# Two-layer conditioned trunk: state-space mixer, forget-gate attention and squared-ReLU MLPs

A Trainium2 kernel in Tile, and a series of changes to it. Each change is traced through the code, then its result is given.

The kernel keeps the residual h of 256 tokens by 2048 features in SBUF, with features on partitions, and normalizes and modulates it into U as a rounded part and a remainder. Weight blocks arrive through raw on the sync queue, are split into hi and lo by ScalarE and VectorE, and are multiplied on TensorE into the PSUM pool psA. Layer 0 runs a state-space mixer over eight groups, layer 1 runs forget-gate attention over sixteen heads, and each is followed by an MLP in four chunks. The modulation vectors come from ada_block, whose calls are interleaved with the weight loads. Waits follow from the recorded accesses to each tile, and a slot passes to a later tile of its tag once every access to the earlier one has ended.

## The inputs

The reference program's inputs, by name, type and shape:

~~~text
x: float32 [1, 256, 2048]
c: float32 [1, 2048]
norm_mix: float32 [2, 2048]
norm_mlp: float32 [2, 2048]
w_ada: float32 [2, 2048, 12288]
b_ada: float32 [2, 12288]
w_up: float32 [2, 2048, 8192]
w_down: float32 [2, 8192, 2048]
ssd_w_in: float32 [1, 2048, 10304]
ssd_conv_w: float32 [1, 4, 6144]
ssd_conv_b: float32 [1, 6144]
ssd_dt_bias: float32 [1, 64]
ssd_A_log: float32 [1, 64]
ssd_D: float32 [1, 64]
ssd_gnorm: float32 [1, 4096]
ssd_w_out: float32 [1, 4096, 2048]
fox_w_in: float32 [1, 2048, 6160]
fox_b_f: float32 [1, 16]
fox_w_out: float32 [1, 2048, 2048]
final_norm: float32 [2048]
~~~

## The kernel

This version passes the check below.

~~~python
from contextlib import ExitStack
import concourse.bass as bass
import concourse.tile as tile
from concourse import mybir
from concourse._compat import with_exitstack
F32 = mybir.dt.float32
F32R = mybir.dt.float32r
I32 = mybir.dt.int32
AF = mybir.ActivationFunctionType
ALU = mybir.AluOpType
AX = mybir.AxisListType
PSUM = bass.MemoryType.PSUM
P = 128
T = 256
D = 2048
KT = 16
FF = 8192
DI = 4096
G = 8
EPS = 1e-6
STEPS = (4, 4, 4, 4)
C_NMIX, C_NMLP, C_FIN, C_BADA = 0, 32, 64, 80
C_CW, C_CB, C_GN = 272, 464, 512
C_DTB, C_ALOG, C_DSK, C_BF = 544, 608, 672, 736
C_N = 752
K_ID, K_TRI, K_LOW, K_I2, K_QM = 0, 128, 256, 384, 448
K_N = 576
@with_exitstack
def hybrid_trunk(ctx: ExitStack, tc: tile.TileContext, xT, c, cols, consts, wada, wz, wdt, wx, wo,
                 up, down, wf, wv, wqk, wfo, outT):
    nc = tc.nc
    pool = lambda name, bufs, **kw: ctx.enter_context(tc.tile_pool(name=name, bufs=bufs, **kw))
    const = pool("const", 1)
    raw = pool("raw", 3)
    hl = pool("hl", 2)
    act = pool("act", 12)
    tmp = pool("tmp", 2)
    xq = pool("xq", 2)
    sm = pool("sm", 2)
    psA = pool("psA", 4, space=PSUM)
    psY = pool("psY", 2, space=PSUM)
    psS = pool("psS", 2, space=PSUM)
    mm = nc.tensor.matmul
    V, S, Q = nc.vector, nc.scalar, nc.gpsimd
    h = const.tile([P, KT, T], F32, name="h")
    U = const.tile([P, KT, 2 * T], F32R, name="U")
    cond = const.tile([P, D], F32, name="cond")
    cc = const.tile([P, C_N], F32, name="cc")
    kk = const.tile([P, K_N], F32, name="kk")
    nc.sync.dma_start(out=h, in_=xT)
    nc.scalar.dma_start(out=cond, in_=c.partition_broadcast(P))
    nc.scalar.dma_start(out=cc, in_=cols)
    nc.scalar.dma_start(out=kk, in_=consts)
    S.activation(out=cond, in_=cond, func=AF.Silu)
    ident = kk[:, K_ID:K_ID + P]
    tri = kk[:, K_TRI:K_TRI + P]
    low = kk[:, K_LOW:K_LOW + P]
    qmask = kk[:, K_QM:K_QM + P]
    sel = const.tile([P, 64], F32R, name="sel")
    V.tensor_copy(out=sel, in_=kk[:, K_I2:K_I2 + 64])
    ones = const.tile([P, P], F32, name="ones")
    V.memset(ones, 1.0)
    mods = [const.tile([P, 96], F32, name=f"mod{i}") for i in range(2)]
    s1s = [const.tile([P, 32], F32, name=f"s1{i}") for i in range(2)]
    sqa = const.tile([P, T], F32, name="sqa")
    rcol = const.tile([P, 8], F32, name="rcol")
    def ada_block(l, fb):
        w = raw.tile([P, 4096], F32, name="w")
        nc.sync.dma_start(out=w, in_=wada[l, fb])
        for j in range(2):
            col = mods[l][:, 2 * fb + j:2 * fb + j + 1]
            V.scalar_tensor_tensor(out=w[:, j * D:(j + 1) * D], in0=w[:, j * D:(j + 1) * D], scalar=1.0, in1=cond,
                                   op0=ALU.mult, op1=ALU.mult, accum_out=col)
        cs = slice(2 * fb, 2 * fb + 2)
        V.tensor_tensor(out=mods[l][:, cs], in0=mods[l][:, cs], in1=cc[:, C_BADA + 96 * l + 2 * fb:C_BADA + 96 * l + 2 * fb + 2],
                        op=ALU.add)
        sec, b = fb // 8, fb % 8
        if sec in (1, 4):
            n0 = (C_NMIX if sec == 1 else C_NMLP) + 16 * l + 2 * b
            o0 = (0 if sec == 1 else 16) + 2 * b
            V.scalar_tensor_tensor(out=s1s[l][:, o0:o0 + 2], in0=mods[l][:, cs], scalar=1.0, in1=cc[:, n0:n0 + 2],
                                   op0=ALU.add, op1=ALU.mult)
    ada_queue = [(0, fb) for fb in range(16, 48)]
    for sec in (0, 1, 2, 3, 4, 5):
        ada_queue += [(1, sec * 8 + b) for b in range(8)]
    ada_done = [0]
    pace = [0]
    def pump(n=1):
        for _ in range(n):
            if ada_done[0] < len(ada_queue):
                ada_block(*ada_queue[ada_done[0]])
                ada_done[0] += 1
    def need(l, sec):
        i = ada_queue.index((l, sec * 8 + 7))
        while ada_done[0] <= i:
            pump()
    def load(src):
        pace[0] += 1
        if pace[0] % 2 == 0:
            pump()
        w = raw.tile([P, 4096], F32, name="w")
        nc.sync.dma_start(out=w, in_=src)
        return w
    def split(wv, n):
        hi = hl.tile([P, n], F32R, name="hi", padded_shape=[P, 1024]) if n != 1024 else hl.tile([P, n], F32R, name="hi")
        lo = hl.tile([P, n], F32R, name="lo", padded_shape=[P, 1024]) if n != 1024 else hl.tile([P, n], F32R, name="lo")
        S.copy(out=hi, in_=wv)
        V.tensor_tensor(out=lo, in0=wv, in1=hi.bitcast(F32), op=ALU.subtract)
        return hi, lo
    def wstat(src, rhs, evac, nk=KT):
        w = load(src)
        for pr in range(KT // nk):
            pt = [psA.tile([P, 2 * T], F32, name="pt") for _ in range(2)]
            for kt in range(nk):
                k = kt % 4
                if k == 0:
                    o = (pr * nk + kt) * 256
                    hi, lo = split(w[:, o:o + 1024], 1024)
                r = rhs(kt)
                for f in range(2):
                    o = k * 256 + f * P
                    mm(pt[f], hi[:, o:o + P], r, start=(kt == 0), stop=False, skip_group_check=True)
                    mm(pt[f][:, T:], lo[:, o:o + P], r[:, 0:T], start=False, stop=(kt == nk - 1), skip_group_check=True)
            for f in range(2):
                evac(2 * pr + f, pt[f])
    def xstat(hi, lo, w0, n, kt, pts, first, last):
        for tt in range(2):
            uh = U[:, kt, tt * P:(tt + 1) * P]
            ul = U[:, kt, T + tt * P:T + (tt + 1) * P]
            mm(pts[tt], uh, hi[:, w0:w0 + n], start=first[tt], stop=False, skip_group_check=True)
            mm(pts[tt], uh, lo[:, w0:w0 + n], start=False, stop=False, skip_group_check=True)
            mm(pts[tt], ul, hi[:, w0:w0 + n], start=False, stop=last, skip_group_check=True)
    def rsqrt(dst, v, n):
        g = sm.tile([P, n], I32, name="rs_g", padded_shape=[P, 2])
        t = sm.tile([P, n], F32, name="rs_t", padded_shape=[P, 2])
        V.tensor_scalar(out=g, in0=v.bitcast(I32), scalar1=1, scalar2=None, op0=ALU.logical_shift_right)
        V.tensor_scalar(out=dst.bitcast(I32), in0=g, scalar1=-1, scalar2=0x5F3759DF, op0=ALU.mult, op1=ALU.add)
        for _ in range(4):
            V.tensor_tensor(out=t, in0=dst, in1=dst, op=ALU.mult)
            V.tensor_tensor(out=t, in0=t, in1=v, op=ALU.mult)
            V.tensor_scalar(out=t, in0=t, scalar1=-0.5, scalar2=1.5, op0=ALU.mult, op1=ALU.add)
            V.tensor_tensor(out=dst, in0=dst, in1=t, op=ALU.mult)
    def square_acc(ft):
        if ft == 0:
            S.activation(out=sqa, in_=h[:, ft, :], func=AF.Square)
        else:
            sq = tmp.tile([P, T], F32, name="sq")
            S.activation(out=sq, in_=h[:, ft, :], func=AF.Square)
            Q.tensor_tensor(out=sqa, in0=sqa, in1=sq, op=ALU.add)
    def norm_bc():
        ss = psS.tile([P, T], F32, name="s")
        for tt in range(2):
            mm(ss[:, tt:tt + 1], sqa[:, tt * P:(tt + 1) * P], ones[:, 0:1], start=True, stop=True)
        v = sm.tile([P, 2], F32, name="nv")
        V.tensor_scalar(out=v, in0=ss[:, 0:2], scalar1=1.0 / D, scalar2=EPS, op0=ALU.mult, op1=ALU.add)
        r = sm.tile([P, 2], F32, name="nr")
        rsqrt(r, v, 2)
        dg = tmp.tile([P, T], F32, name="sq")
        bc = psS.tile([P, T], F32, name="s")
        for tt in range(2):
            V.tensor_scalar(out=dg[:, tt * P:(tt + 1) * P], in0=ident, scalar1=r[:, tt:tt + 1], scalar2=None, op0=ALU.mult)
        mm(bc, ones, dg, start=True, stop=True)
        rb = tmp.tile([P, T], F32, name="rb", bufs=1)
        S.copy(out=rb, in_=bc)
        return rb
    def make_u(rb, kt, s1, sh):
        t = tmp.tile([P, T], F32, name="t", bufs=3)
        V.tensor_tensor(out=t, in0=h[:, kt, :], in1=rb, op=ALU.mult)
        u = tmp.tile([P, T], F32, name="u")
        S.activation(out=u, in_=t, func=AF.Identity, scale=s1, bias=sh)
        S.copy(out=U[:, kt, 0:T], in_=u)
        V.tensor_tensor(out=U[:, kt, T:], in0=u, in1=U[:, kt, 0:T].bitcast(F32), op=ALU.subtract)
    def modulate(l, sec):
        need(l, sec + 1)
        rb = norm_bc()
        for kt in range(KT):
            make_u(rb, kt, s1s[l][:, (0 if sec == 0 else 16) + kt:(0 if sec == 0 else 16) + kt + 1],
                   mods[l][:, sec * 16 + kt:sec * 16 + kt + 1])
    def full(dst, pt):
        t = tmp.tile([P, T], F32, name="t", bufs=3)
        S.copy(out=t, in_=pt[:, T:])
        V.tensor_tensor(out=dst, in0=pt[:, 0:T], in1=t, op=ALU.add)
    def residual(l, sec, ft, pt, last):
        g = mods[l][:, sec * 16 + ft:sec * 16 + ft + 1]
        t = tmp.tile([P, T], F32, name="t", bufs=3)
        S.activation(out=t, in_=pt[:, T:], func=AF.Identity, scale=g)
        Q.tensor_tensor(out=h[:, ft, :], in0=h[:, ft, :], in1=t, op=ALU.add)
        V.scalar_tensor_tensor(out=h[:, ft, :], in0=pt[:, 0:T], scalar=g, in1=h[:, ft, :], op0=ALU.mult, op1=ALU.add)
        if last:
            square_acc(ft)
    def softplus(x, n, sign):
        a = sm.tile([P, n], F32, name="sp_a", padded_shape=[P, 128], bufs=1)
        b = sm.tile([P, n], F32, name="sp_b", padded_shape=[P, 128], bufs=1)
        q = sm.tile([P, n], F32, name="sp_q", padded_shape=[P, 128], bufs=1)
        V.scalar_tensor_tensor(out=a, in0=x, scalar=-1.0, in1=x, op0=ALU.mult, op1=ALU.max)
        S.activation(out=a, in_=a, func=AF.Exp, scale=-1.0)
        V.tensor_scalar(out=b, in0=a, scalar1=2.0, scalar2=None, op0=ALU.add)
        V.reciprocal(out=b, in_=b)
        V.tensor_tensor(out=a, in0=a, in1=b, op=ALU.mult)
        V.tensor_tensor(out=b, in0=a, in1=a, op=ALU.mult)
        V.tensor_scalar(out=q, in0=b, scalar1=1.0 / 19.0, scalar2=None, op0=ALU.mult)
        for k in range(8, 0, -1):
            V.scalar_tensor_tensor(out=q, in0=q, scalar=1.0 / (2 * k + 1), in1=b, op0=ALU.add, op1=ALU.mult)
        V.scalar_tensor_tensor(out=q, in0=q, scalar=1.0, in1=a, op0=ALU.add, op1=ALU.mult)
        V.tensor_scalar(out=x, in0=x, scalar1=float(sign), scalar2=0.0, op0=ALU.mult, op1=ALU.max)
        V.scalar_tensor_tensor(out=x, in0=q, scalar=2.0, in1=x, op0=ALU.mult, op1=ALU.add)
    def rows(dup, carry):
        ps = psS.tile([P, T], F32, name="s")
        mm(ps[:, 0:P], dup[:, 0, :], tri, start=True, stop=True)
        if carry:
            mm(ps[:, P:], dup[:, 0, :], ones, start=True, stop=False)
        mm(ps[:, P:], dup[:, 1, :], tri, start=not carry, stop=True)
        r = tmp.tile([P, T], F32R, name="rows", bufs=1)
        S.copy(out=r, in_=ps)
        V.tensor_tensor(out=r[64:128, :], in0=ps[64:128, :], in1=r[64:128, :].bitcast(F32), op=ALU.subtract)
        return r
    def mlp(l):
        modulate(l, 3)
        for ch in range(4):
            acts = []
            def up_evac(f, pt):
                s = tmp.tile([P, T], F32, name="u")
                full(s, pt)
                a = tmp.tile([P, T], F32, name="sq")
                V.scalar_tensor_tensor(out=a, in0=s, scalar=0.0, in1=s, op0=ALU.max, op1=ALU.mult)
                d = acts[-1][:, f, :]
                S.copy(out=d[:, 0:T], in_=a)
                V.tensor_tensor(out=d[:, T:], in0=a, in1=d[:, 0:T].bitcast(F32), op=ALU.subtract)
            for fb in range(8):
                acts.append(act.tile([P, 2, 2 * T], F32R, name="a4"))
                wstat(up[l, ch, fb], lambda kt: U[:, kt, :], up_evac)
            if ch == 0:
                need(l, 5)
            for fb in range(8):
                wstat(down[l, ch, fb], lambda kt: acts[kt // 2][:, kt % 2, :],
                      lambda f, pt: residual(l, 5, 2 * fb + f, pt, ch == 3))
    for ft in range(KT):
        square_acc(ft)
    rb = norm_bc()
    zt = [act.tile([P, 2, 512], F32, name="a4") for _ in range(G)]
    k0 = 0
    for st, nk in enumerate(STEPS):
        for b in range(k0 // 2, (k0 + nk) // 2):
            ada_block(0, b)
            ada_block(0, 8 + b)
        for kt in range(k0, k0 + nk):
            make_u(rb, kt, s1s[0][:, kt:kt + 1], mods[0][:, kt:kt + 1])
        gw = 8 // nk
        for gp in range(8 // gw):
            w = raw.tile([P, 4096], F32, name="w")
            nc.sync.dma_start(out=w, in_=wz[st * 4 + gp])
            for j in range(gw):
                g = gp * gw + j
                pts = [psA.tile([P, 512], F32, name="pt") for _ in range(2)]
                for k2 in range(nk // 2):
                    o = (j * nk + 2 * k2) * 512
                    hi, lo = split(w[:, o:o + 1024], 1024)
                    for k in range(2):
                        i = 2 * k2 + k
                        xstat(hi, lo, k * 512, 512, k0 + i, pts, (i == 0, i == 0), i == nk - 1)
                for tt in range(2):
                    d = zt[g][:, tt, :]
                    if st == 0:
                        S.copy(out=d, in_=pts[tt])
                    else:
                        V.tensor_tensor(out=d, in0=pts[tt], in1=d, op=ALU.add)
                    if k0 + nk == KT:
                        S.activation(out=d, in_=d, func=AF.Silu)
        k0 += nk
    def narrow(src, n):
        w = raw.tile([P, KT * n], F32, name="w", padded_shape=[P, 4096])
        nc.sync.dma_start(out=w, in_=src)
        hi, lo = split(w, KT * n)
        pt = psA.tile([P, 512], F32, name="pt")
        for kt in range(KT):
            xstat(hi, lo, kt * n, n, kt, [pt[:, 0:n], pt[:, n:2 * n]], (kt == 0, False), kt == KT - 1)
        return pt[:, 0:2 * n].rearrange("p (a n) -> p a n", a=2)
    pdt = narrow(wdt, 64)
    dt = const.tile([P, 2, 64], F32, name="dt")
    for tt in range(2):
        V.tensor_tensor(out=dt[:, tt, :], in0=pdt[:, tt, :], in1=cc[:, C_DTB:C_DTB + 64], op=ALU.add)
    softplus(dt.rearrange("p a n -> p (a n)"), 128, 1)
    Arow = sm.tile([P, 64], F32, name="Arow", bufs=1)
    S.activation(out=Arow, in_=cc[:, C_ALOG:C_ALOG + 64], func=AF.Exp)
    da = tmp.tile([P, 2, P], F32, name="u")
    for tt in range(2):
        for j in range(2):
            V.scalar_tensor_tensor(out=da[:, tt, j * 64:(j + 1) * 64], in0=Arow, scalar=-1.0, in1=dt[:, tt, :],
                                   op0=ALU.mult, op1=ALU.mult)
    arow = rows(da, False)
    pc = psS.tile([P, T], F32, name="s")
    for tt in range(2):
        mm(pc[:, tt * 64:(tt + 1) * 64], tri, da[:, tt, 0:64], start=True, stop=True)
    mm(pc[:, 128:192], low, da[:, 0, 0:64], start=True, stop=True)
    acol = const.tile([P, 192], F32, name="acol")
    S.copy(out=acol, in_=pc[:, 0:192])
    zacts = []
    for g in range(G):
        xc = [None] * 6
        fts = (32 + g, 40 + g, 4 * g, 4 * g + 1, 4 * g + 2, 4 * g + 3)
        def conv_evac(i, pt):
            ft = fts[i]
            xp = tmp.tile([P, T + 4], F32, name="xp")
            V.memset(xp[:, 0:4], 0.0)
            full(xp[:, 4:], pt)
            y = xq.tile([P, T], F32, name="xa" if i > 1 else "bc", bufs=2)
            w = lambda j: cc[:, C_CW + 4 * ft + j:C_CW + 4 * ft + j + 1]
            V.tensor_scalar(out=y, in0=xp[:, 4:], scalar1=w(3), scalar2=cc[:, C_CB + ft:C_CB + ft + 1], op0=ALU.mult, op1=ALU.add)
            for j in range(3):
                V.scalar_tensor_tensor(out=y, in0=xp[:, j + 1:j + 1 + T], scalar=w(j), in1=y, op0=ALU.mult, op1=ALU.add)
            S.activation(out=y, in_=y, func=AF.Silu)
            xc[i] = y
        xt = xq.tile([P, 2, 512], F32, name="xt", bufs=1)
        def x_tok(b):
            px = psS.tile([P, 2, 2 * P], F32, name="s")
            for f in range(2):
                for tt in range(2):
                    nc.tensor.transpose(out=px[:, tt, f * P:(f + 1) * P], in_=xc[2 * b + f][:, tt * P:(tt + 1) * P],
                                        identity=ident)
            S.copy(out=xt[:, :, (b - 1) * 256:b * 256], in_=px)
        for b in range(3):
            wstat(wx[g, b], lambda kt: U[:, kt, :], lambda f, pt: conv_evac(2 * b + f, pt))
            if b == 0:
                Sm = xq.tile([P, 3, P], F32, name="Sm")
                sc = psS.tile([P, 3, P], F32, name="s")
                mm(sc[:, 0:2, :].rearrange("p a t -> p (a t)"), xc[0][:, 0:P], xc[1], start=True, stop=True)
                mm(sc[:, 2, :], xc[0][:, P:], xc[1][:, P:], start=True, stop=True)
                V.tensor_tensor(out=Sm[:, 0, :], in0=sc[:, 0, :], in1=tri, op=ALU.mult)
                S.copy(out=Sm[:, 1, :], in_=sc[:, 1, :])
                V.tensor_tensor(out=Sm[:, 2, :], in0=sc[:, 2, :], in1=tri, op=ALU.mult)
            else:
                x_tok(b)
        py = [psY.tile([P, 512], F32, name="py") for _ in range(2)]
        for jp in range(4):
            bc = psS.tile([P, 2, T], F32, name="s")
            e = xq.tile([P, 2, 3, P], F32, name="e")
            for i in range(2):
                hd = 8 * g + 2 * jp + i
                mm(bc[:, i, :], sel[:, hd:hd + 1].to_broadcast([P, P]), arow, start=True, stop=True)
            for i in range(2):
                hd = 8 * g + 2 * jp + i
                for tt in range(2):
                    V.tensor_scalar(out=e[:, i, 2 * tt, :], in0=bc[:, i, tt * P:(tt + 1) * P],
                                    scalar1=acol[:, 64 * tt + hd:64 * tt + hd + 1], scalar2=0.0, op0=ALU.subtract, op1=ALU.min)
                S.activation(out=e[:, i, 1, :], in_=bc[:, i, P:], func=AF.Exp, bias=acol[:, 128 + hd:129 + hd])
                S.activation(out=e[:, i, 0::2, :], in_=e[:, i, 0::2, :], func=AF.Exp)
                V.scalar_tensor_tensor(out=e[:, i, 0:2, :], in0=e[:, i, 0:2, :], scalar=dt[:, 0, hd:hd + 1], in1=Sm[:, 0:2, :],
                                       op0=ALU.mult, op1=ALU.mult)
                V.scalar_tensor_tensor(out=e[:, i, 2, :], in0=e[:, i, 2, :], scalar=dt[:, 1, hd:hd + 1], in1=Sm[:, 2, :],
                                       op0=ALU.mult, op1=ALU.mult)
                j = 2 * jp + i
                cs = slice(64 * j, 64 * j + 64)
                mm(py[0][:, cs], e[:, i, 0, :], xt[:, 0, cs], start=(j == 0), stop=True, skip_group_check=True)
                mm(py[1][:, cs], e[:, i, 1, :], xt[:, 0, cs], start=(j == 0), stop=False, skip_group_check=True)
                mm(py[1][:, cs], e[:, i, 2, :], xt[:, 1, cs], start=False, stop=True, skip_group_check=True)
        sv = sm.tile([P, 2], F32, name="gv")
        for tt in range(2):
            xh = xt[:, tt, :].rearrange("p (a n) -> p a n", a=8)
            V.tensor_tensor(out=xh, in0=xh, in1=cc[:, C_DSK + 8 * g:C_DSK + 8 * g + 8].unsqueeze(2).to_broadcast([P, 8, 64]),
                            op=ALU.mult)
            V.tensor_tensor(out=xt[:, tt, :], in0=py[tt], in1=xt[:, tt, :], op=ALU.add)
            V.tensor_tensor(out=xt[:, tt, :], in0=xt[:, tt, :], in1=zt[g][:, tt, :], op=ALU.mult)
            S.activation(out=zt[g][:, tt, :], in_=xt[:, tt, :], func=AF.Square, accum_out=sv[:, tt:tt + 1])
        V.tensor_scalar(out=sv, in0=sv, scalar1=1.0 / 512, scalar2=EPS, op0=ALU.mult, op1=ALU.add)
        rg = sm.tile([P, 2], F32, name="gr")
        rsqrt(rg, sv, 2)
        for tt in range(2):
            V.tensor_scalar(out=xt[:, tt, :], in0=xt[:, tt, :], scalar1=rg[:, tt:tt + 1], scalar2=None, op0=ALU.mult)
        for i in range(2):
            zacts.append(act.tile([P, 2, 2 * T], F32R, name="a4"))
            pz = psS.tile([P, 2, T], F32, name="s")
            for f in range(2):
                for tt in range(2):
                    nc.tensor.transpose(out=pz[:, f, tt * P:(tt + 1) * P], in_=xt[:, tt, (2 * i + f) * P:(2 * i + f + 1) * P],
                                        identity=ident)
            for f in range(2):
                d = zacts[-1][:, f, :]
                gn = cc[:, C_GN + 4 * g + 2 * i + f:C_GN + 4 * g + 2 * i + f + 1]
                S.activation(out=d[:, 0:T], in_=pz[:, f, :], func=AF.Copy, scale=gn)
                V.scalar_tensor_tensor(out=d[:, T:], in0=pz[:, f, :], scalar=gn, in1=d[:, 0:T].bitcast(F32),
                                       op0=ALU.mult, op1=ALU.subtract)
        if g % 2 == 1:
            qr = g // 2
            need(0, 2)
            ya = zacts
            zacts = []
            for fb in range(4):
                wstat(wo[qr, fb], lambda kt: ya[kt // 2][:, kt % 2, :],
                      lambda f, pt: residual(0, 2, 4 * fb + f, pt, qr == 3), 8)
    mlp(0)
    modulate(1, 0)
    pf = narrow(wf, 16)
    lf = sm.tile([P, 2, 16], F32, name="lf", bufs=1)
    for tt in range(2):
        V.tensor_tensor(out=lf[:, tt, :], in0=pf[:, tt, :], in1=cc[:, C_BF:C_BF + 16], op=ALU.add)
    softplus(lf.rearrange("p a n -> p (a n)"), 32, -1)
    dup = tmp.tile([P, 2, P], F32, name="u")
    V.memset(dup, 0.0)
    for j in range(2):
        V.tensor_copy(out=dup[:, :, 64 * j:64 * j + 16], in_=lf)
    crow = rows(dup, True)
    pc = psS.tile([P, T], F32, name="s")
    mm(pc[:, 0:16], tri, lf[:, 0, :], start=True, stop=True)
    mm(pc[:, 16:32], ones, lf[:, 0, :], start=True, stop=False)
    mm(pc[:, 16:32], tri, lf[:, 1, :], start=False, stop=True)
    ccol = const.tile([P, 32], F32, name="ccol")
    S.activation(out=ccol, in_=pc[:, 0:32], func=AF.Copy, scale=-1.0)
    vt = [act.tile([P, 2, 512], F32, name="a4") for _ in range(4)]
    for nb in range(4):
        pts = [psA.tile([P, 512], F32, name="pt") for _ in range(2)]
        for kh in range(2):
            w = load(wv[nb, kh])
            for s in range(4):
                hi, lo = split(w[:, s * 1024:(s + 1) * 1024], 1024)
                for k in range(2):
                    kt = kh * 8 + s * 2 + k
                    xstat(hi, lo, k * 512, 512, kt, pts, (kt == 0, kt == 0), kt == 15)
        for tt in range(2):
            S.copy(out=vt[nb][:, tt, :], in_=pts[tt])
    oacts = []
    for hp in range(8):
        qk = [None] * 4
        def qk_evac(i, pt):
            y = xq.tile([P, T], F32, name="bc" if i < 2 else "xa", bufs=2)
            if i < 2:
                t = tmp.tile([P, T], F32, name="t", bufs=3)
                S.activation(out=t, in_=pt[:, T:], func=AF.Copy, scale=float(P) ** -0.5)
                V.scalar_tensor_tensor(out=y, in0=pt[:, 0:T], scalar=float(P) ** -0.5, in1=t, op0=ALU.mult, op1=ALU.add)
            else:
                full(y, pt)
            qk[i] = y
        for b in range(2):
            wstat(wqk[hp, b], lambda kt: U[:, kt, :], lambda f, pt: qk_evac(2 * b + f, pt))
        oacts.append(act.tile([P, 2, 2 * T], F32R, name="a4"))
        for f in range(2):
            hd = 2 * hp + f
            q, k = qk[f], qk[2 + f]
            pb = psS.tile([P, T], F32, name="s")
            mm(pb, sel[:, hd:hd + 1].to_broadcast([P, P]), crow, start=True, stop=True)
            ck = tmp.tile([P, T], F32, name="u")
            S.copy(out=ck, in_=pb)
            cm = tmp.tile([P, 2, P], F32, name="sq")
            V.tensor_tensor(out=cm, in0=ck.rearrange("p (a t) -> p a t", a=2), in1=qmask.unsqueeze(1).to_broadcast([P, 2, P]),
                            op=ALU.add)
            pq = psS.tile([P, 3 * P], F32, name="s")
            mm(pq[:, 0:P], q[:, 0:P], k[:, 0:P], start=True, stop=True)
            mm(pq[:, P:], q[:, P:], k, start=True, stop=True)
            e = xq.tile([P, 3 * P], F32, name="e", padded_shape=[P, 6 * P])
            s2 = sm.tile([P, 2], F32, name="gv")
            m2 = sm.tile([P, 2], F32, name="gr")
            for o, tt, bias in ((0, 0, cm[:, 0, :]), (P, 1, ck[:, 0:P]), (2 * P, 1, cm[:, 1, :])):
                V.scalar_tensor_tensor(out=e[:, o:o + P], in0=pq[:, o:o + P], scalar=ccol[:, 16 * tt + hd:16 * tt + hd + 1],
                                       in1=bias, op0=ALU.add, op1=ALU.add)
            for b, sl in ((0, slice(0, P)), (1, slice(P, 3 * P))):
                V.tensor_reduce(out=m2[:, b:b + 1], in_=e[:, sl], axis=AX.X, op=ALU.max, negate=True)
                S.activation(out=e[:, sl], in_=e[:, sl], func=AF.Exp, bias=m2[:, b:b + 1], accum_out=s2[:, b:b + 1])
            V.reciprocal(out=s2, in_=s2)
            for b, sl in ((0, slice(0, P)), (1, slice(P, 3 * P))):
                V.tensor_scalar(out=e[:, sl], in0=e[:, sl], scalar1=s2[:, b:b + 1], scalar2=None, op0=ALU.mult)
            pT = xq.tile([P, 3, P], F32, name="Sm")
            pp = psY.tile([P, 3, P], F32, name="py")
            for i in range(3):
                nc.tensor.transpose(out=pp[:, i, :], in_=e[:, i * P:(i + 1) * P], identity=ident)
            S.copy(out=pT, in_=pp)
            po = psY.tile([P, T], F32, name="py")
            vs = [vt[hd // 4][:, tt, (hd % 4) * P:(hd % 4 + 1) * P] for tt in range(2)]
            mm(po, vs[0], pT[:, 0:2, :].rearrange("p a t -> p (a t)"), start=True, stop=False, skip_group_check=True)
            mm(po[:, P:], vs[1], pT[:, 2, :], start=False, stop=True, skip_group_check=True)
            d = oacts[-1][:, f, :]
            S.copy(out=d[:, 0:T], in_=po)
            V.tensor_tensor(out=d[:, T:], in0=po, in1=d[:, 0:T].bitcast(F32), op=ALU.subtract)
    need(1, 2)
    for fb in range(8):
        wstat(wfo[fb], lambda kt: oacts[kt // 2][:, kt % 2, :], lambda f, pt: residual(1, 2, 2 * fb + f, pt, True))
    mlp(1)
    rb = norm_bc()
    for b in range(4):
        ot = act.tile([P, 4, T], F32, name="a4")
        for j in range(4):
            ft = 4 * b + j
            V.scalar_tensor_tensor(out=ot[:, j, :], in0=h[:, ft, :], scalar=cc[:, C_FIN + ft:C_FIN + ft + 1], in1=rb,
                                   op0=ALU.mult, op1=ALU.mult)
        nc.sync.dma_start(out=outT[:, 4 * b:4 * b + 4, :], in_=ot)
def kernel(x, c, norm_mix, norm_mlp, w_ada, b_ada, w_up, w_down, ssd_w_in, ssd_conv_w, ssd_conv_b, ssd_dt_bias,
           ssd_A_log, ssd_D, ssd_gnorm, ssd_w_out, fox_w_in, fox_b_f, fox_w_out, final_norm):
    import numpy as np
    import concourse.bacc as bacc
    from concourse.bass_utils import run_bass_kernel_spmd
    x, c, norm_mix, norm_mlp, w_ada, b_ada, w_up, w_down, ssd_w_in, ssd_conv_w, ssd_conv_b, ssd_dt_bias, ssd_A_log, \
        ssd_D, ssd_gnorm, ssd_w_out, fox_w_in, fox_b_f, fox_w_out, final_norm = map(np.asarray, (
            x, c, norm_mix, norm_mlp, w_ada, b_ada, w_up, w_down, ssd_w_in, ssd_conv_w, ssd_conv_b, ssd_dt_bias, ssd_A_log,
            ssd_D, ssd_gnorm, ssd_w_out, fox_w_in, fox_b_f, fox_w_out, final_norm))
    def stat(w):
        n = w.shape[1] // 256
        return w.reshape(KT, P, n, 256).transpose(2, 1, 0, 3).reshape(n, P, 4096)
    def colz(v):
        return v.reshape(-1, P).T
    def row(v):
        return np.broadcast_to(v.reshape(1, -1), (P, v.size))
    w_in = ssd_w_in[0]
    wz = w_in[:, :DI].reshape(4, 4, P, 4, 2, 512).transpose(0, 3, 2, 4, 1, 5).reshape(16, P, 4096)
    wxb = w_in[:, DI:DI + 6144]
    sect = []
    for g in range(G):
        sect += [wxb[:, DI + g * P:DI + (g + 1) * P], wxb[:, DI + 1024 + g * P:DI + 1024 + (g + 1) * P],
                 wxb[:, 512 * g:512 * (g + 1)]]
    wx = stat(np.concatenate(sect, 1)).reshape(G, 3, P, 4096)
    wdt = w_in[:, DI + 6144:].reshape(KT, P, 64).transpose(1, 0, 2).reshape(P, KT * 64)
    wo = ssd_w_out[0].reshape(4, 8, P, 4, 2, 256).transpose(0, 3, 2, 4, 1, 5).reshape(4, 4, P, 4096)
    upb = np.stack([stat(w_up[l]).reshape(4, 8, P, 4096) for l in range(2)])
    downb = np.stack([np.stack([stat(w_down[l][i * D:(i + 1) * D]) for i in range(4)]) for l in range(2)])
    fw = fox_w_in[0]
    sect = []
    for i in range(8):
        sect += [fw[:, 256 * i:256 * (i + 1)], fw[:, D + 256 * i:D + 256 * (i + 1)]]
    wqk = stat(np.concatenate(sect, 1)).reshape(8, 2, P, 4096)
    wv = fw[:, 2 * D:3 * D].reshape(2, 8, P, 4, 512).transpose(3, 0, 2, 1, 4).reshape(4, 2, P, 4096)
    wf = fw[:, 3 * D:].reshape(KT, P, 16).transpose(1, 0, 2).reshape(P, KT * 16)
    wfo = stat(fox_w_out[0])
    wada = w_ada.transpose(0, 2, 1).reshape(2, 48, 2, P, D).transpose(0, 1, 3, 2, 4).reshape(2, 48, P, 2 * D)
    cw = ssd_conv_w[0].reshape(4, 48, P).transpose(2, 1, 0).reshape(P, 192)
    cols = np.concatenate([colz(norm_mix), colz(norm_mlp), colz(final_norm), colz(b_ada), cw, colz(ssd_conv_b),
                           colz(ssd_gnorm), row(ssd_dt_bias), row(ssd_A_log), row(ssd_D), row(fox_b_f)], 1)
    i = np.arange(P)
    consts = np.concatenate([np.eye(P), i[:, None] <= i[None, :], i[:, None] > i[None, :],
                             (i[:, None] % 64) == np.arange(64)[None, :],
                             np.where(i[:, None] >= i[None, :], 0.0, -1e30)], 1).astype(np.float32)
    xT = x[0].T.reshape(KT, P, T).transpose(1, 0, 2)
    ins = {"xT": xT, "c": c[0], "cols": cols, "consts": consts, "wada": wada, "wz": wz, "wdt": wdt, "wx": wx, "wo": wo,
           "up": upb, "down": downb, "wf": wf, "wv": wv, "wqk": wqk, "wfo": wfo}
    nc = bacc.Bacc("TRN2", target_bir_lowering=False, num_devices=1)
    arrays, args = {}, []
    for name, a in ins.items():
        a = np.ascontiguousarray(a)
        arrays[f"in_{name}"] = a
        args.append(nc.dram_tensor(f"in_{name}", a.shape, mybir.dt.from_np(a.dtype), kind="ExternalInput").ap())
    args.append(nc.dram_tensor("out_0", (P, KT, T), F32, kind="ExternalOutput").ap())
    with tile.TileContext(nc) as tc:
        hybrid_trunk(tc, *args)
    r = run_bass_kernel_spmd(nc, [arrays], core_ids=[0])
    o = r.results[0]["out_0"]
    return np.ascontiguousarray(o.transpose(1, 0, 2).reshape(D, T).T)[None]
~~~

## The check

Each version is built for the chip and then run in the instruction-level simulator with its race detector on. The run must end, and the outputs must be finite and agree with the reference within bounds. A version can fail by a data race (a PSUM bank conflict among them), a semaphore race, a deadlock, NaN or inf, wrong values, a read of memory that it has not written, or a refusal by the build. The simulator fills memory that was never written with NaN and refuses most reads of bytes that still belong to an earlier tile. Tile gives a tile its slot at its first write; tiles of one tag take their slots in the order in which the code first writes them, while other ready work may be reordered; a deadlock over slots is found when the kernel is built.

## Change 1, to the kernel above

~~~diff
--- before.py
+++ after.py
@@ -39,7 +39,7 @@
     sm = pool("sm", 2)
     psA = pool("psA", 4, space=PSUM)
     psY = pool("psY", 2, space=PSUM)
-    psS = pool("psS", 2, space=PSUM)
+    psS = pool("psS", 4, space=PSUM)
     mm = nc.tensor.matmul
     V, S, Q = nc.vector, nc.scalar, nc.gpsimd
     h = const.tile([P, KT, T], F32, name="h")
~~~

The change raises the buffer count of the PSUM pool psS from two to four, leaving psA at four and psY at two. Two things are to be checked: whether every tile of tag s still fits the one bank that its slot occupies, and whether the slots of psA, psY and psS together fit the eight PSUM banks of a partition.

The largest tiles of tag `s` are `px`, declared `[P, 2, 2 * P]`, and `bc` and `pz`, declared `[P, 2, T]`. Each holds 512 fp32 values, which is 2048 bytes per partition. `sc` and `pq` hold 1536 bytes and the `[P, T]` tiles hold 1024. A slot takes the size of its tag's largest tile, padded to a bank. The Trainium skill, page "PSUM — Partial Sum Buffer", gives a bank as 2 KiB, so one slot is one bank and every tile fits it.

The same page counts eight banks per partition. `psA = pool("psA", 4, space=PSUM)` carries only tag `pt`, whose tiles are 512 fp32 wide, and takes four banks. `psY = pool("psY", 2, space=PSUM)` carries only `py` and takes two. All three pools are entered into the same `ExitStack` and stay open together, so they cannot share banks.

Six banks are taken when `psS` is placed, and two remain. Its single tag with four slots needs four. The sum is ten banks against eight, and `psS` cannot be allocated.

Verdict: the build refuses it.

Result: the version was refused by the build.

~~~text
ValueError: Not enough space for pool "psS" with 8 kb per partition, max_allocated=0 in MemoryType.PSUM. There was 2 banks left
  Pool allocated at kernel.py:32
  line 539, in kernel: hybrid_trunk(tc, *args)
~~~

## Change 2, to the kernel above

~~~diff
--- before.py
+++ after.py
@@ -405,8 +405,9 @@
     mm(pc[:, 16:32], tri, lf[:, 1, :], start=False, stop=True)
     ccol = const.tile([P, 32], F32, name="ccol")
     S.activation(out=ccol, in_=pc[:, 0:32], func=AF.Copy, scale=-1.0)
-    vt = [act.tile([P, 2, 512], F32, name="a4") for _ in range(4)]
-    for nb in range(4):
+    vt = [None] * 4
+    def values(nb):
+        vt[nb] = act.tile([P, 2, 512], F32, name="a4")
         pts = [psA.tile([P, 512], F32, name="pt") for _ in range(2)]
         for kh in range(2):
             w = load(wv[nb, kh])
@@ -419,6 +420,9 @@
             S.copy(out=vt[nb][:, tt, :], in_=pts[tt])
     oacts = []
     for hp in range(8):
+        if hp % 4 == 0:
+            values(hp // 2)
+            values(hp // 2 + 1)
         qk = [None] * 4
         def qk_evac(i, pt):
             y = xq.tile([P, T], F32, name="bc" if i < 2 else "xa", bufs=2)
~~~

The change moves the projection of the four vt tiles into a function values, called for two tiles before hp 0 and two before hp 4. Two things are to be checked: whether vt[hd // 4] has been written before each head reads it, and whether the a4 tiles, in their new order of first writes, always find a free slot among the twelve of act.

Head `hd = 2 * hp + f` reads `vt[hd // 4]`, and `hd // 4` equals `hp // 2`. Iterations 0 to 3 therefore read `vt[0]` and `vt[1]`, and iterations 4 to 7 read `vt[2]` and `vt[3]`. The calls at `hp` 0 project tiles 0 and 1, and those at `hp` 4 project tiles 2 and 3, ahead of that iteration's heads. Each call fills both `tt` halves through `S.copy(out=vt[nb][:, tt, :], in_=pts[tt])`. The later calls read `U` as `modulate(1, 0)` left it, since its next writer is the `modulate(l, 3)` of `mlp(1)`.

The a4 tiles are first written in the order `vt[0]`, `vt[1]`, four `oacts`, `vt[2]`, `vt[3]`, four `oacts`. That is 4 + 8 = 12 tiles, so they fit twelve slots even with none released. The slots they inherit belong to `acts` of `mlp(0)`, whose last readers are `down` matmuls that need no later a4 tile. The `acts` of `mlp(1)` wait for heads, `wfo` matmuls and the `down` matmuls of earlier chunks, all of which stand earlier. Every wait points backwards.

Verdict: it passes the check.

Result: the version passed the check.

## Change 3, to the kernel above

~~~diff
--- before.py
+++ after.py
@@ -282,7 +282,7 @@
     softplus(dt.rearrange("p a n -> p (a n)"), 128, 1)
     Arow = sm.tile([P, 64], F32, name="Arow", bufs=1)
     S.activation(out=Arow, in_=cc[:, C_ALOG:C_ALOG + 64], func=AF.Exp)
-    da = tmp.tile([P, 2, P], F32, name="u")
+    da = sm.tile([P, 2, P], F32, name="da", bufs=1)
     for tt in range(2):
         for j in range(2):
             V.scalar_tensor_tensor(out=da[:, tt, j * 64:(j + 1) * 64], in0=Arow, scalar=-1.0, in1=dt[:, tt, :],
@@ -394,7 +394,7 @@
     for tt in range(2):
         V.tensor_tensor(out=lf[:, tt, :], in0=pf[:, tt, :], in1=cc[:, C_BF:C_BF + 16], op=ALU.add)
     softplus(lf.rearrange("p a n -> p (a n)"), 32, -1)
-    dup = tmp.tile([P, 2, P], F32, name="u")
+    dup = sm.tile([P, 2, P], F32, name="da", bufs=1)
     V.memset(dup, 0.0)
     for j in range(2):
         V.tensor_copy(out=dup[:, :, 64 * j:64 * j + 16], in_=lf)
~~~

The change takes da and dup out of tag u of tmp and gives them a single-buffered tag da in sm. Two things are to be checked: whether all reads of da by rows and the pc matmuls end before dup takes its slot, and whether SBUF has room per partition for the added tag beside every other pool.

`da` is read by the two `tri` matmuls in `rows(da, False)`, by two `pc` matmuls on `da[:, tt, 0:64]`, and by the one with `low`. All five stand before the loop over `g`. `dup` is first written by `V.memset(dup, 0.0)`, after `mlp(0)`, and nothing reads `da` from there on. One slot serves both tiles in turn.

The bytes per partition ahead of `sm` are 66912 for `const`, 49152 for `raw`, 16384 for `hl`, 49152 for `act`, 11328 for `tmp` and 17408 for `xq`, together 210336. Tag `u` still serves `make_u`, `up_evac` and `ck`, so `tmp` does not shrink. The Trainium skill, page "SBUF — State Buffer", gives about 208 KiB usable, or about 212992 bytes, which leaves about 2656.

In `sm`, the three `sp_` tags take 1536 bytes, `Arow` 256, `lf` 128, and six double-buffered small tags, each slot rounded up to 32 bytes, 384. That is 2304. `da` adds 2 × 128 × 4 = 1024, making 3328, so `sm` cannot be placed.

Verdict: the build refuses it.

Result: the version was refused by the build.

~~~text
ValueError: Not enough space for pool "sm" with 3.25 kb per partition, max_allocated=0 in MemoryType.SB. There was 2.4375 kb per partition left
  Pool allocated at kernel.py:32
  line 539, in kernel: hybrid_trunk(tc, *args)
~~~

## Change 4, to the kernel above

~~~diff
--- before.py
+++ after.py
@@ -435,34 +435,40 @@
         for f in range(2):
             hd = 2 * hp + f
             q, k = qk[f], qk[2 + f]
-            pb = psS.tile([P, T], F32, name="s")
-            mm(pb, sel[:, hd:hd + 1].to_broadcast([P, P]), crow, start=True, stop=True)
+            ps = [psS.tile([P, T], F32, name="s") for _ in range(3)]
+            mm(ps[2], sel[:, hd:hd + 1].to_broadcast([P, P]), crow, start=True, stop=True)
             ck = tmp.tile([P, T], F32, name="u")
-            S.copy(out=ck, in_=pb)
-            cm = tmp.tile([P, 2, P], F32, name="sq")
-            V.tensor_tensor(out=cm, in0=ck.rearrange("p (a t) -> p a t", a=2), in1=qmask.unsqueeze(1).to_broadcast([P, 2, P]),
-                            op=ALU.add)
-            pq = psS.tile([P, 3 * P], F32, name="s")
-            mm(pq[:, 0:P], q[:, 0:P], k[:, 0:P], start=True, stop=True)
-            mm(pq[:, P:], q[:, P:], k, start=True, stop=True)
-            e = xq.tile([P, 3 * P], F32, name="e", padded_shape=[P, 6 * P])
+            S.copy(out=ck, in_=ps[2])
+            cm = tmp.tile([P, T], F32, name="sq")
+            for b in range(2):
+                V.tensor_tensor(out=cm[:, b * P:(b + 1) * P], in0=ck[:, b * P:(b + 1) * P], in1=qmask, op=ALU.add)
+            mm(ps[0][:, 0:P], q[:, 0:P], k[:, 0:P], start=True, stop=True)
+            mm(ps[1], q[:, P:], k, start=True, stop=True)
+            e = xq.tile([P, 3, P], F32, name="e")
             s2 = sm.tile([P, 2], F32, name="gv")
             m2 = sm.tile([P, 2], F32, name="gr")
-            for o, tt, bias in ((0, 0, cm[:, 0, :]), (P, 1, ck[:, 0:P]), (2 * P, 1, cm[:, 1, :])):
-                V.scalar_tensor_tensor(out=e[:, o:o + P], in0=pq[:, o:o + P], scalar=ccol[:, 16 * tt + hd:16 * tt + hd + 1],
-                                       in1=bias, op0=ALU.add, op1=ALU.add)
+            ef = e.rearrange("p a t -> p (a t)")
+            V.scalar_tensor_tensor(out=ef[:, 0:P], in0=ps[0][:, 0:P], scalar=ccol[:, hd:hd + 1], in1=cm[:, 0:P],
+                                   op0=ALU.add, op1=ALU.add)
+            V.scalar_tensor_tensor(out=ef[:, P:2 * P], in0=ps[1][:, 0:P], scalar=ccol[:, 16 + hd:17 + hd], in1=ck[:, 0:P],
+                                   op0=ALU.add, op1=ALU.add)
+            V.scalar_tensor_tensor(out=ef[:, 2 * P:], in0=ps[1][:, P:], scalar=ccol[:, 16 + hd:17 + hd], in1=cm[:, P:],
+                                   op0=ALU.add, op1=ALU.add)
             for b, sl in ((0, slice(0, P)), (1, slice(P, 3 * P))):
-                V.tensor_reduce(out=m2[:, b:b + 1], in_=e[:, sl], axis=AX.X, op=ALU.max, negate=True)
-                S.activation(out=e[:, sl], in_=e[:, sl], func=AF.Exp, bias=m2[:, b:b + 1], accum_out=s2[:, b:b + 1])
+                V.tensor_reduce(out=m2[:, b:b + 1], in_=ef[:, sl], axis=AX.X, op=ALU.max, negate=True)
+                S.activation(out=ef[:, sl], in_=ef[:, sl], func=AF.Exp, bias=m2[:, b:b + 1], accum_out=s2[:, b:b + 1])
             V.reciprocal(out=s2, in_=s2)
             for b, sl in ((0, slice(0, P)), (1, slice(P, 3 * P))):
-                V.tensor_scalar(out=e[:, sl], in0=e[:, sl], scalar1=s2[:, b:b + 1], scalar2=None, op0=ALU.mult)
+                V.tensor_scalar(out=ef[:, sl], in0=ef[:, sl], scalar1=s2[:, b:b + 1], scalar2=None, op0=ALU.mult)
             pT = xq.tile([P, 3, P], F32, name="Sm")
-            pp = psY.tile([P, 3, P], F32, name="py")
-            for i in range(3):
-                nc.tensor.transpose(out=pp[:, i, :], in_=e[:, i * P:(i + 1) * P], identity=ident)
-            S.copy(out=pT, in_=pp)
-            po = psY.tile([P, T], F32, name="py")
+            p0 = psS.tile([P, T], F32, name="s")
+            p1 = psS.tile([P, T], F32, name="s")
+            nc.tensor.transpose(out=p0[:, 0:P], in_=e[:, 0, :], identity=ident)
+            nc.tensor.transpose(out=p0[:, P:], in_=e[:, 1, :], identity=ident)
+            nc.tensor.transpose(out=p1[:, 0:P], in_=e[:, 2, :], identity=ident)
+            S.copy(out=pT[:, 0:2, :], in_=p0)
+            S.copy(out=pT[:, 2, :], in_=p1[:, 0:P])
+            po = psS.tile([P, T], F32, name="s")
             vs = [vt[hd // 4][:, tt, (hd % 4) * P:(hd % 4 + 1) * P] for tt in range(2)]
             mm(po, vs[0], pT[:, 0:2, :].rearrange("p a t -> p (a t)"), start=True, stop=False, skip_group_check=True)
             mm(po[:, P:], vs[1], pT[:, 2, :], start=False, stop=True, skip_group_check=True)
~~~

The change rebuilds the attention head's scores, transposes and output product on psS tiles of [P, T], and allocates e as [P, 3, P] without padding. Two things are to be checked: whether ps, p0, p1 and po, in order of first write, can share the two slots of tag s, and whether e can share its tag with the larger e of the earlier phase.

The three `ps` tiles are declared together, but a slot is taken at the first write, and the code writes `ps[2]`, then `ps[0]`, then `ps[1]`. `ps[2]` and `ps[0]` take the two slots. `ps[1]` takes over from `ps[2]` once `S.copy(out=ck, in_=ps[2])` has read it, and that copy needs nothing from `ps[1]`.

`p0` then waits for the one read of `ps[0]` into `ef[:, 0:P]`, and `p1` for the two reads of `ps[1]`. `po` follows when `S.copy(out=pT[:, 0:2, :], in_=p0)` has ended, and its matmuls need `pT` anyway. Each wait is on an earlier reader, and never more than two tiles are needed at once. The unwritten halves `ps[0][:, P:]` and `p1[:, P:]` are not read.

The earlier `e` is `[P, 2, 3, P]`, 3072 bytes, and the new one is `[P, 3, P]`, 1536 bytes. A tag's slots are sized to its largest tile, so the smaller `e` fits. `ef` covers all 384 columns, and its three sums keep the `ccol` columns `hd` and `16 + hd`.

Verdict: it passes the check.

Result: the version passed the check.

## Change 5, on top of change 2

~~~diff
--- before.py
+++ after.py
@@ -32,8 +32,8 @@
     pool = lambda name, bufs, **kw: ctx.enter_context(tc.tile_pool(name=name, bufs=bufs, **kw))
     const = pool("const", 1)
     raw = pool("raw", 3)
-    hl = pool("hl", 2)
-    act = pool("act", 12)
+    hl = pool("hl", 3)
+    act = pool("act", 10)
     tmp = pool("tmp", 2)
     xq = pool("xq", 2)
     sm = pool("sm", 2)
~~~

The change gives hl three buffers per tag instead of two and act ten instead of twelve. Two things are to be checked: whether the pools still fit a partition of SBUF with the third hi and lo, and whether every a4 tile among zt, zacts, acts, vt and oacts gets a slot from ten without waiting on a release that depends on it.

`hi` and `lo` are 1024 fp32 wide, 4096 bytes per partition each. A third buffer for both tags adds 8192 bytes. An a4 tile is `[P, 2, 512]` fp32, also 4096 bytes, and two fewer slots remove 8192. The SBUF total is that of the version it starts from, so `sm`, the last SBUF pool, finds the same room.

In group 0, `zt[0]` has its last access in the `Square` activation before `zacts` are written, leaving 7 + 2 = 9 live. In group 1, six `zt` and four `zacts` make ten. `wo` then frees the four, and later groups hold fewer `zt`. A chunk of `mlp` holds eight `acts`; the next chunk's third waits for the previous chunk's `down` matmuls, which need only a4 tiles already written.

The first a4 tiles of attention wait on `down` matmuls of `mlp(0)`, which stand earlier. `vt[0]` is last read at `hp` 1 and `vt[1]` at `hp` 3. From `hp` 4 on, two `vt` and eight `oacts` make ten. The next `acts` wait on the last heads and the `wfo` matmuls, which stand earlier, so no wait closes a circle.

Verdict: it passes the check.

Result: the version passed the check.

## Change 6, to the kernel above

~~~diff
--- before.py
+++ after.py
@@ -438,7 +438,7 @@
             pb = psS.tile([P, T], F32, name="s")
             mm(pb, sel[:, hd:hd + 1].to_broadcast([P, P]), crow, start=True, stop=True)
             ck = tmp.tile([P, T], F32, name="u")
-            S.copy(out=ck, in_=pb)
+            S.activation(out=ck, in_=pb, func=AF.Copy, scale=-1.0)
             cm = tmp.tile([P, 2, P], F32, name="sq")
             V.tensor_tensor(out=cm, in0=ck.rearrange("p (a t) -> p a t", a=2), in1=qmask.unsqueeze(1).to_broadcast([P, 2, P]),
                             op=ALU.add)
~~~

The change copies pb into ck through an activation with scale -1.0 instead of a plain copy. Two things are to be checked: whether cm, built from ck and qmask, still excludes every later key, and whether ck has the sign that, added to ccol, makes the bias the query's cumulative log forget gate minus the key's.

`qmask` is 0 where the query row is at or after the key column and -1e30 elsewhere. `cm` is still `ck` plus `qmask`, and a gate sum of either sign is negligible beside 1e30, so a later key's exponential becomes 0. The middle block uses `ck[:, 0:P]` for the second query half against the first key half, where every key is earlier. The mask holds.

`softplus(lf.rearrange("p a n -> p (a n)"), 32, -1)` leaves softplus of the negated gate, which is minus the log forget gate. `tri` sums it over tokens, so with C the cumulative log gate, `crow` and `pb` hold -C of the key along columns. `ccol` is `pc` with `scale=-1.0`, hence +C of the query on each partition.

A plain `ck` is -C of the key, and the bias is C of the query minus C of the key. With `scale=-1.0` it becomes their sum. The query's term is constant along a row and cancels in the softmax; the key's term has the opposite sign. Earlier keys gain the weight that decay should remove, and the outputs are finite but wrong.

Verdict: it gives wrong values.

Result: the version gave wrong values.

~~~text
output 0 (1, 256, 2048): relative error 9.770e-02 (under 2e-2 is asked for); farthest at (0, 70, 197): -0.1722712367773056 for -1.2483304738998413
~~~

## Change 7, to the kernel above

~~~diff
--- before.py
+++ after.py
@@ -366,19 +366,16 @@
         rsqrt(rg, sv, 2)
         for tt in range(2):
             V.tensor_scalar(out=xt[:, tt, :], in0=xt[:, tt, :], scalar1=rg[:, tt:tt + 1], scalar2=None, op0=ALU.mult)
-        for i in range(2):
-            zacts.append(act.tile([P, 2, 2 * T], F32R, name="a4"))
-            pz = psS.tile([P, 2, T], F32, name="s")
-            for f in range(2):
-                for tt in range(2):
-                    nc.tensor.transpose(out=pz[:, f, tt * P:(tt + 1) * P], in_=xt[:, tt, (2 * i + f) * P:(2 * i + f + 1) * P],
-                                        identity=ident)
-            for f in range(2):
-                d = zacts[-1][:, f, :]
-                gn = cc[:, C_GN + 4 * g + 2 * i + f:C_GN + 4 * g + 2 * i + f + 1]
-                S.activation(out=d[:, 0:T], in_=pz[:, f, :], func=AF.Copy, scale=gn)
-                V.scalar_tensor_tensor(out=d[:, T:], in0=pz[:, f, :], scalar=gn, in1=d[:, 0:T].bitcast(F32),
-                                       op0=ALU.mult, op1=ALU.subtract)
+        for i in range(4):
+            if i % 2 == 0:
+                zacts.append(act.tile([P, 2, 2 * T], F32R, name="a4"))
+            d = zacts[-1][:, i % 2, :]
+            pz = psS.tile([P, T], F32, name="s")
+            for tt in range(2):
+                nc.tensor.transpose(out=pz[:, tt * P:(tt + 1) * P], in_=xt[:, tt, i * P:(i + 1) * P], identity=ident)
+            gn = cc[:, C_GN + 4 * g + i:C_GN + 4 * g + i + 1]
+            S.activation(out=d[:, 0:T], in_=pz, func=AF.Copy, scale=gn)
+            V.scalar_tensor_tensor(out=d[:, T:], in0=pz, scalar=gn, in1=d[:, 0:T].bitcast(F32), op0=ALU.mult, op1=ALU.subtract)
         if g % 2 == 1:
             qr = g // 2
             need(0, 2)
~~~

The change replaces two pz tiles of two feature blocks each by four single-block pz tiles, and takes a new zacts tile at every even i. Two things are to be checked: whether each zacts half holds the feature block and gn column that wo expects at that kt, and whether the four pz tiles can pass through psS's two slots after both readers finish.

For group `g`, step `i` transposes feature columns `i * P` to `(i + 1) * P` of `xt`, scales them by column `C_GN + 4 * g + i`, and writes half `i % 2` of the newest `zacts` tile. A tile is appended at `i` 0 and 2, so two groups give four. The reader is `ya[kt // 2][:, kt % 2, :]` with `kt` from 0 to 7, so `kt` is `4 * (g % 2) + i`. `wo` is packed with eight row blocks per `qr`, and block `8 * qr + kt` equals `4 * g + i`. Data, `gn` and weights agree.

Each `pz` is `[P, T]`, 1024 bytes, inside a one-bank slot. Two transposes fill both halves; `S.activation` and then `V.scalar_tensor_tensor` read it. A slot is released only after all accessors, so `pz` of step 2 waits for both readers of step 0, and step 3 for those of step 1.

Those readers need only `gn`, `pz`, a `zacts` slot and, for the second, the half that the first wrote. At most ten of twelve a4 slots are needed, in group 1 with six unread `zt` and four `zacts`, so the readers always finish.

Verdict: it passes the check.

Result: the version passed the check.
